# Pacing of the AdaLN modulation sums across the head-pair loop of the attention phase

A Trainium2 kernel in Tile, reviewed for correctness before it was run.

## The reference

~~~python
import jax, jax.numpy as jnp
from jax import lax
import numpy as np
D_MODEL = 1024
BATCH = 1
SEQ = 1024
DEPTH = 1
SSM_HEADS = 16
SSM_HEAD_DIM = 64
SSM_WIDTH = SSM_HEADS * SSM_HEAD_DIM
SSM_GROUPS = 2
SSM_STATE = 128
CONV_WIDTH = 4
CHUNK = 128
CONV_DIM = SSM_WIDTH + 2 * SSM_GROUPS * SSM_STATE
ATT_HEADS = 16
ATT_HEAD_DIM = 64
ATT_WIDTH = ATT_HEADS * ATT_HEAD_DIM
Q_BLOCK = 128
MIX_WIDTH = SSM_WIDTH + ATT_WIDTH
D_FF = 4 * D_MODEL
SPLITS = [SSM_WIDTH,
          SSM_WIDTH + CONV_DIM,
          SSM_WIDTH + CONV_DIM + SSM_HEADS,
          SSM_WIDTH + CONV_DIM + SSM_HEADS + ATT_WIDTH,
          SSM_WIDTH + CONV_DIM + SSM_HEADS + 2 * ATT_WIDTH,
          SSM_WIDTH + CONV_DIM + SSM_HEADS + 3 * ATT_WIDTH]
IN_COLS = SPLITS[-1] + ATT_HEADS
DEEPNORM_ALPHA = (2.0 * DEPTH) ** 0.25
DEEPNORM_BETA = (8.0 * DEPTH) ** -0.25
LN_EPS = 1e-5
RMS_EPS = 1e-5
kernel_name = "hymba_ssd_fox_deepnorm_adaln"
def layer_norm(x, g, b):
    xf = x.astype(jnp.float32)
    mu = jnp.mean(xf, axis=-1, keepdims=True)
    var = jnp.mean(jnp.square(xf - mu), axis=-1, keepdims=True)
    return ((xf - mu) * lax.rsqrt(var + LN_EPS) * g + b).astype(x.dtype)
def rms_norm(x, w):
    xf = x.astype(jnp.float32)
    return xf * lax.rsqrt(jnp.mean(xf * xf, axis=-1, keepdims=True) + RMS_EPS) * w
def causal_depthwise_conv(u, w, b):
    out = lax.conv_general_dilated(
        u, w[:, None, :].astype(u.dtype), window_strides=(1,),
        padding=[(CONV_WIDTH - 1, 0)], dimension_numbers=('NWC', 'WIO', 'NWC'),
        feature_group_count=u.shape[-1])
    return out + b
def segsum(a):
    cs = jnp.cumsum(a, axis=-1)
    diff = cs[..., :, None] - cs[..., None, :]
    t = a.shape[-1]
    mask = jnp.tril(jnp.ones((t, t), dtype=bool))
    return jnp.where(mask, diff, -jnp.inf)
def ssd_chunked(xh, dt, A, Bm, Cm):
    b, s, h, p = xh.shape
    g, n = Bm.shape[-2], Bm.shape[-1]
    e = h // g
    nc = s // CHUNK
    xc = (xh.astype(jnp.float32) * dt[..., None]).reshape(b, nc, CHUNK, g, e, p)
    Bc = Bm.astype(jnp.float32).reshape(b, nc, CHUNK, g, n)
    Cc = Cm.astype(jnp.float32).reshape(b, nc, CHUNK, g, n)
    a = (dt * A).reshape(b, nc, CHUNK, g, e).transpose(0, 3, 4, 1, 2)
    a_cs = jnp.cumsum(a, axis=-1)
    decay_in = jnp.exp(segsum(a))
    cb = jnp.einsum('bclgn,bcsgn->bgcls', Cc, Bc)
    scores = cb[:, :, None] * decay_in
    y_diag = jnp.einsum('bgecls,bcsgep->bclgep', scores, xc)
    decay_to_end = jnp.exp(a_cs[..., -1:] - a_cs).transpose(0, 3, 4, 1, 2)
    states = jnp.einsum('bclgn,bclgep->bcgepn', Bc, xc * decay_to_end[..., None])
    chunk_tot = jnp.pad(a_cs[..., -1], [(0, 0), (0, 0), (0, 0), (1, 0)])
    decay_chunk = jnp.exp(segsum(chunk_tot))
    states = jnp.concatenate([jnp.zeros_like(states[:, :1]), states], axis=1)
    new_states = jnp.einsum('bgezc,bcgepn->bzgepn', decay_chunk, states)
    prev_states = new_states[:, :-1]
    decay_out = jnp.exp(a_cs).transpose(0, 3, 4, 1, 2)
    y_off = jnp.einsum('bclgn,bcgepn->bclgep', Cc, prev_states) * decay_out[..., None]
    return (y_diag + y_off).reshape(b, s, h, p)
def forgetting_attention(q, k, v, log_f):
    s, d = q.shape[1], q.shape[-1]
    scale = d ** -0.5
    cum = jnp.cumsum(log_f, axis=1).transpose(0, 2, 1)
    outs = []
    for i in range(s // Q_BLOCK):
        q0, q1 = i * Q_BLOCK, (i + 1) * Q_BLOCK
        logits = jnp.einsum('bqhd,bkhd->bhqk', q[:, q0:q1], k[:, :q1],
                            preferred_element_type=jnp.float32) * scale
        logits = logits + (cum[:, :, q0:q1, None] - cum[:, :, None, :q1])
        mask = jnp.arange(q0, q1)[:, None] >= jnp.arange(q1)[None, :]
        logits = jnp.where(mask, logits, -jnp.inf)
        probs = jax.nn.softmax(logits, axis=-1)
        outs.append(jnp.einsum('bhqk,bkhd->bqhd', probs.astype(v.dtype), v[:, :q1]))
    return jnp.concatenate(outs, axis=1)
def hybrid_mixer(h, w_in, conv_w, conv_b, dt_bias, a_log, d_skip, ssm_norm_w, f_bias,
                 attn_norm_w, w_out):
    b, s, _ = h.shape
    proj = jnp.einsum('bsd,dk->bsk', h, w_in)
    z, xbc, dt_raw, q, k, v, f_raw = jnp.split(proj, SPLITS, axis=-1)
    xbc = jax.nn.silu(causal_depthwise_conv(xbc, conv_w, conv_b))
    xs, Bm, Cm = jnp.split(xbc, [SSM_WIDTH, SSM_WIDTH + SSM_GROUPS * SSM_STATE], axis=-1)
    xs = xs.reshape(b, s, SSM_HEADS, SSM_HEAD_DIM)
    Bm = Bm.reshape(b, s, SSM_GROUPS, SSM_STATE)
    Cm = Cm.reshape(b, s, SSM_GROUPS, SSM_STATE)
    dt = jax.nn.softplus(dt_raw.astype(jnp.float32) + dt_bias)
    A = -jnp.exp(a_log.astype(jnp.float32))
    y = ssd_chunked(xs, dt, A, Bm, Cm) + d_skip[:, None] * xs
    y_ssm = rms_norm(y.reshape(b, s, SSM_WIDTH) * jax.nn.silu(z), ssm_norm_w)
    q = q.reshape(b, s, ATT_HEADS, ATT_HEAD_DIM)
    k = k.reshape(b, s, ATT_HEADS, ATT_HEAD_DIM)
    v = v.reshape(b, s, ATT_HEADS, ATT_HEAD_DIM)
    log_f = jax.nn.log_sigmoid(f_raw.astype(jnp.float32) + f_bias)
    y_att = forgetting_attention(q, k, v, log_f).reshape(b, s, ATT_WIDTH)
    y_att = rms_norm(y_att, attn_norm_w)
    y_mix = jnp.concatenate([y_ssm, y_att.astype(y_ssm.dtype)], axis=-1)
    return jnp.einsum('bsk,kd->bsd', y_mix.astype(h.dtype), w_out)
def setup_inputs(seed: int = 0) -> dict:
    key = jax.random.key(seed)
    ks = jax.random.split(key, 24)
    f32 = jnp.float32
    nrm = lambda k, shape, s: jax.random.normal(k, shape, f32) * s
    dt0 = jnp.exp(jax.random.uniform(ks[6], (DEPTH, SSM_HEADS), f32,
                                     np.log(1e-3).astype(np.float32), np.log(1e-1).astype(np.float32)))
    return {
        "x": nrm(ks[0], (BATCH, SEQ, D_MODEL), 1.0),
        "c": nrm(ks[1], (BATCH, D_MODEL), 1.0),
        "w_ada": nrm(ks[2], (DEPTH, D_MODEL, 6 * D_MODEL), 0.5 * D_MODEL ** -0.5),
        "b_ada": nrm(ks[3], (DEPTH, 6 * D_MODEL), 0.01),
        "w_in": nrm(ks[4], (DEPTH, D_MODEL, IN_COLS), D_MODEL ** -0.5),
        "conv_w": nrm(ks[5], (DEPTH, CONV_WIDTH, CONV_DIM), CONV_WIDTH ** -0.5),
        "conv_b": nrm(ks[7], (DEPTH, CONV_DIM), 0.01),
        "dt_bias": dt0 + jnp.log(-jnp.expm1(-dt0)),
        "a_log": jnp.log(jax.random.uniform(ks[8], (DEPTH, SSM_HEADS), f32, 1.0, 16.0)),
        "d_skip": 1.0 + nrm(ks[9], (DEPTH, SSM_HEADS), 0.1),
        "ssm_norm_w": 1.0 + nrm(ks[10], (DEPTH, SSM_WIDTH), 0.05),
        "f_bias": jax.random.uniform(ks[11], (DEPTH, ATT_HEADS), f32, 1.0, 4.0),
        "attn_norm_w": 1.0 + nrm(ks[12], (DEPTH, ATT_WIDTH), 0.05),
        "w_out": nrm(ks[13], (DEPTH, MIX_WIDTH, D_MODEL), DEEPNORM_BETA * MIX_WIDTH ** -0.5),
        "ln1_g": 1.0 + nrm(ks[14], (DEPTH, D_MODEL), 0.05),
        "ln1_b": nrm(ks[15], (DEPTH, D_MODEL), 0.01),
        "w_ff_in": nrm(ks[16], (DEPTH, D_MODEL, D_FF), D_MODEL ** -0.5),
        "w_ff_out": nrm(ks[17], (DEPTH, D_FF, D_MODEL), DEEPNORM_BETA * D_FF ** -0.5),
        "ln2_g": 1.0 + nrm(ks[18], (DEPTH, D_MODEL), 0.05),
        "ln2_b": nrm(ks[19], (DEPTH, D_MODEL), 0.01),
    }
def reference(x, c, w_ada, b_ada, w_in, conv_w, conv_b, dt_bias, a_log, d_skip, ssm_norm_w,
              f_bias, attn_norm_w, w_out, ln1_g, ln1_b, w_ff_in, w_ff_out, ln2_g, ln2_b):
    c_act = jax.nn.silu(c)
    for l in range(DEPTH):
        mod = jnp.einsum('bd,de->be', c_act, w_ada[l]) + b_ada[l]
        sh1, sc1, g1, sh2, sc2, g2 = [m[:, None, :] for m in jnp.split(mod, 6, axis=-1)]
        h = x * (1.0 + sc1) + sh1
        y = hybrid_mixer(h, w_in[l], conv_w[l], conv_b[l], dt_bias[l], a_log[l], d_skip[l],
                         ssm_norm_w[l], f_bias[l], attn_norm_w[l], w_out[l])
        x = layer_norm(DEEPNORM_ALPHA * x + (1.0 + g1) * y, ln1_g[l], ln1_b[l])
        h = x * (1.0 + sc2) + sh2
        ff = jnp.einsum('bsf,fd->bsd',
                        jnp.square(jax.nn.relu(jnp.einsum('bsd,df->bsf', h, w_ff_in[l]))),
                        w_ff_out[l])
        x = layer_norm(DEEPNORM_ALPHA * x + (1.0 + g2) * ff, ln2_g[l], ln2_b[l])
    return x
_drawn_inputs = setup_inputs
def setup_inputs(seed=0):
    import zlib
    import numpy as np
    out = dict(_drawn_inputs(seed))
    spreads = {}
    factors = {'b_ada': 3.593,
     'conv_b': 8.0,
     'ssm_norm_w': 3.402,
     'attn_norm_w': 3.369,
     'ln1_b': 5.587,
     'ln2_b': 5.694}
    for name, (base, spread) in spreads.items():
        noise = np.random.default_rng([zlib.crc32(name.encode()), seed]).standard_normal(out[name].shape)
        drawn = base * np.exp(spread * noise) if base else spread * noise
        out[name] = __import__('jax').numpy.asarray(drawn.astype(out[name].dtype))
    for name, factor in factors.items():
        out[name] = (out[name] * factor).astype(out[name].dtype)
    return out
~~~

## The kernel before

This version produced NaN or inf:

~~~text
NonfiniteError: grow2_6390 has 65536 nan elements, 50%
~~~

~~~python
from contextlib import ExitStack, contextmanager
import concourse.bass as bass
import concourse.tile as tile
from concourse import mybir
from concourse.masks import make_identity
from concourse._compat import with_exitstack
F32 = mybir.dt.float32
F32R = mybir.dt.float32r
BF16 = mybir.dt.bfloat16
AF = mybir.ActivationFunctionType
ALU = mybir.AluOpType
PSUM = bass.MemoryType.PSUM
DRAM = bass.MemoryType.DRAM
P = 128
D = 1024
T = 1024
KT = D // P
TB = T // P
NH = 16
NPAIR = 8
NF = 32
ALPHA = 2.0 ** 0.25
LN_EPS = 1e-5
RMS_EPS = 1e-5
NEG = -1.0e30
TAPS = None
@with_exitstack
def layer_kernel(ctx, tc, x, xT, c, w_ada, b_ada_t, b_ada, w_in, w_dtf, conv_w, conv_b, dtf_bias,
                 a_log, d_skip, norm_w, w_out, ln1_t, ln_rows, w1, w2, out):
    nc = tc.nc
    def tap(name, t):
        if TAPS is not None and name in TAPS:
            shape = list(t.shape)
            o = nc.dram_tensor(f"tap_{name}", shape, F32, kind="ExternalOutput").ap()
            nc.sync.dma_start(out=o, in_=t)
    cst = ctx.enter_context(tc.tile_pool(name="cst", bufs=1))
    sb = ctx.enter_context(tc.tile_pool(name="sb", bufs=1))
    sm = ctx.enter_context(tc.tile_pool(name="sm", bufs=4))
    ps = ctx.enter_context(tc.tile_pool(name="ps", bufs=1, space=PSUM))
    dr = ctx.enter_context(tc.tile_pool(name="dr", bufs=1, space=DRAM))
    SLOTS = {"hx": 8, "qk": 8, "v": 4, "w": 3, "raw": 2, "P": 5, "pt": 4, "cum": 2, "misc": 3}
    def T4(tag, name, dt=F32, shape=(P, 1024)):
        return sb.tile(list(shape), dt, name=name, tag=tag, bufs=SLOTS[tag])
    def R4(tag, name, shape=(P, 1024)):
        return T4(tag, name, F32R, shape)
    PB = {"mm": 1, "S": 2, "t": 2, "o": 1}
    def PT(tag, name, shape=(P, 512), dt=F32):
        return ps.tile(list(shape), dt, name=name, tag=tag, bufs=PB[tag])
    def mm(o, l, r, start, stop):
        nc.tensor.matmul(o, l, r, start=start, stop=stop)
    def load(o, i):
        return nc.sync.dma_start(out=o, in_=i)
    store = load
    @contextmanager
    def after(ins):
        with tc.issue_after(ins.ins):
            yield
    def split(raw, hi, lo, hi_eng="pool", scale=None, lo_eng="dve"):
        if scale is None:
            if hi_eng == "pool":
                nc.gpsimd.tensor_scalar(hi, raw, 1.0, 1.0, op0=ALU.mult, op1=ALU.mult)
            elif hi_eng == "act":
                nc.scalar.copy(hi, raw)
            else:
                nc.vector.tensor_copy(hi, raw)
            eng = nc.vector if lo_eng == "dve" else nc.gpsimd
            eng.tensor_tensor(lo, raw, hi.bitcast(F32), op=ALU.subtract)
        else:
            nc.scalar.activation(hi, raw, AF.Copy, scale=scale)
            nc.vector.scalar_tensor_tensor(lo, raw, scale, hi.bitcast(F32), op0=ALU.mult, op1=ALU.subtract)
    identf = cst.tile([P, P], F32, name="identf")
    make_identity(nc, identf)
    identb = cst.tile([P, P], BF16, name="identb")
    nc.vector.tensor_copy(identb, identf)
    ones = cst.tile([P, P], F32, name="ones")
    nc.vector.memset(ones, 1.0)
    tri = cst.tile([P, P], F32, name="tri")
    nc.gpsimd.affine_select(tri, ones, pattern=[[1, P]], compare_op=ALU.is_ge, fill=0.0, base=0,
                            channel_multiplier=-1)
    maskf = cst.tile([P, P], F32, name="maskf")
    nc.vector.memset(maskf, 0.0)
    nc.gpsimd.affine_select(maskf, maskf, pattern=[[-1, P]], compare_op=ALU.is_ge, fill=NEG, base=0,
                            channel_multiplier=1)
    maskb = cst.tile([P, P], BF16, name="maskb")
    nc.vector.tensor_copy(maskb, maskf)
    mhalf = cst.tile([P, 8], F32, name="mhalf")
    nc.vector.memset(mhalf, -0.5)
    sgn = cst.tile([P, 32], F32, name="sgn")
    nc.vector.memset(sgn[:, :16], 1.0)
    nc.vector.memset(sgn[:, 16:], -1.0)
    c_sb = cst.tile([P, KT], F32, name="c_sb")
    load(c_sb, c)
    c_act = cst.tile([P, KT], F32, name="c_act")
    nc.scalar.activation(c_act, c_sb, AF.Silu)
    b_t = cst.tile([P, 48], F32, name="b_t")
    load(b_t, b_ada_t)
    SH1, SC1, G1, SH2, SC2, G2 = range(6)
    mod_t = cst.tile([P, 6, KT], F32, name="mod_t")
    def ada_sum(sec, j, tag, name):
        raw = T4(tag, "raw_ada", shape=(P, KT, P))
        load(raw, w_ada[sec * 8 + j])
        nc.gpsimd.tensor_tensor(raw, raw, c_act.unsqueeze(2).broadcast_to([P, KT, P]), op=ALU.mult)
        red = sb.tile([P, P], F32, name="ada_red", tag="q2", bufs=4)
        nc.vector.tensor_reduce(red, raw.rearrange("p k c -> p c k"), axis=mybir.AxisListType.X, op=ALU.add)
        return red
    hT = []
    ADA_TAGS = ["P"] * 5 + ["pt"] * 4 + ["cum"] * 2 + ["P"] * 5
    def h_tile(j):
        pst = PT("t", "ada_ps", (P, 2))
        mm(pst[:, 0:1], ada_sum(SC1, j, ADA_TAGS[2 * j], "r"), ones[:, 0:1], True, True)
        mm(pst[:, 1:2], ada_sum(SH1, j, ADA_TAGS[2 * j + 1], "r"), ones[:, 0:1], True, True)
        nc.vector.scalar_tensor_tensor(mod_t[:, SC1, j:j + 1], pst[:, 0:1], 1.0, b_t[:, 8 + j:9 + j],
                                       op0=ALU.add, op1=ALU.add)
        nc.vector.tensor_tensor(mod_t[:, SH1, j:j + 1], pst[:, 1:2], b_t[:, j:j + 1], op=ALU.add)
        xt = T4("v", "xt")
        load(xt, xT[j * P:(j + 1) * P, :])
        nc.scalar.activation(xt, xt, AF.Identity, scale=mod_t[:, SC1, j:j + 1], bias=mod_t[:, SH1, j:j + 1])
        t = sb.tile([P, 2, T], F32R, name="h_hl", tag="hx", bufs=SLOTS["hx"])
        split(xt, t[:, 0, :], t[:, 1, :], "act")
        hT.append((t[:, 0, :], t[:, 1, :]))
    g_rows = {}
    gsum = {}
    def ada_rest(sec, j):
        red = ada_sum(sec, j, "raw", "r")
        yield
        pst = PT("mm", "adar_ps", (P, P))
        if sec in (G1, G2):
            mm(pst, ones, red, True, True)
            if j == 0:
                gsum[sec] = dr.tile([P, 1024], F32, name=f"grow{sec}")
            g = sb.tile([P, P], F32, name="ada_g", tag="q2", bufs=4)
            nc.vector.tensor_copy(g, pst)
            load(gsum[sec][:, j * P:(j + 1) * P], g)
        else:
            mm(pst[:, 0:1], red, ones[:, 0:1], True, True)
            nc.vector.tensor_tensor(mod_t[:, sec, j:j + 1], pst[:, 0:1], b_t[:, sec * 8 + j:sec * 8 + j + 1], op=ALU.add)
    rest = [(s, j) for s in (SC2, SH2, G2, G1) for j in range(8)]
    pend = []
    def ada_some(n):
        for g in pend:
            next(g, None)
        pend.clear()
        for _ in range(min(n, len(rest))):
            g = ada_rest(*rest.pop(0))
            next(g)
            pend.append(g)
    def w_prep(src, hi_eng="pool", tag="w"):
        raw = T4("raw", "raw_w", shape=(P, KT, P))
        ld = load(raw, src)
        w = []
        for kh in range(2):
            t = R4(tag, "w_hl", (P, 2, 4, P))
            split(raw[:, kh * 4:kh * 4 + 4, :], t[:, 0], t[:, 1], hi_eng)
            w.append(t)
        return w, ld
    def wk_(w, k):
        return w[k // 4][:, 0, k % 4, :], w[k // 4][:, 1, k % 4, :]
    def proj(w, half, M=P, o=None, tag="mm", ks=range(KT)):
        if o is None:
            o = PT(tag, "mm_ps")
        ts = slice(half * 512, half * 512 + 512)
        for k in ks:
            whi, wlo = wk_(w, k)
            mm(o[:M], whi, hT[k][0][:, ts], k == 0, False)
            mm(o[:M], whi, hT[k][1][:, ts], False, False)
            mm(o[:M], wlo, hT[k][0][:, ts], False, k == KT - 1)
        return o
    h_tile(0)
    cw = cst.tile([P, 12, 4], F32, name="cw")
    load(cw, conv_w)
    cb_ = cst.tile([P, 12], F32, name="cb_")
    load(cb_, conv_b)
    dsk = cst.tile([P, 8], F32, name="dsk")
    load(dsk, d_skip)
    nw = cst.tile([P, 16], F32, name="nw")
    load(nw, norm_w)
    l1t = cst.tile([P, 16], F32, name="l1t")
    load(l1t, ln1_t)
    dtfb = cst.tile([P, 32], F32, name="dtfb")
    load(dtfb, dtf_bias.partition_broadcast(P))
    alog = cst.tile([P, 16], F32, name="alog")
    load(alog, a_log.partition_broadcast(P))
    dtf_w = T4("misc", "dtf_w", shape=(P, KT, 32))
    load(dtf_w, w_dtf)
    dtf_t = R4("misc", "dtf_hl", (P, 2, KT, 32))
    split(dtf_w, dtf_t[:, 0], dtf_t[:, 1], "dve")
    ZI, XI, QI, KI, VI = 0, 8, 20, 28, 36
    w_first = [w_prep(w_in[XI + 8], "dve")[0]]
    for j in range(1, KT):
        h_tile(j)
    dtf_raw = T4("misc", "dtf_raw")
    for half in range(2):
        o = proj([dtf_t[:, :, 0:4, :], dtf_t[:, :, 4:8, :]], half, 32, tag=("mm", "o")[half])
        nc.vector.tensor_copy(dtf_raw[:32, half * 512:half * 512 + 512], o[:32])
    tp = PT("t", "t_ps", (P, 8, 32))
    for b in range(TB):
        nc.tensor.transpose(tp[:, b, :], dtf_raw[:32, b * P:(b + 1) * P], identf[:32, :32])
    dtn = cst.tile([P, 8, 32], F32, name="dtn")
    nc.vector.tensor_tensor(dtn, tp, dtfb.unsqueeze(1).broadcast_to([P, 8, 32]), op=ALU.add)
    nc.vector.tensor_tensor(dtn, dtn, sgn.unsqueeze(1).broadcast_to([P, 8, 32]), op=ALU.mult)
    wk = T4("misc", "wk", shape=(P, 4, 256))
    u, s_, s2, q_ = (wk[:, i, :] for i in range(4))
    av = dtn.rearrange("p a b -> p (a b)")
    nc.vector.scalar_tensor_tensor(u, av, -1.0, av, op0=ALU.mult, op1=ALU.min)
    nc.scalar.activation(u, u, AF.Exp)
    nc.vector.tensor_scalar(s_, u, 2.0, None, op0=ALU.add)
    nc.vector.reciprocal(s_, s_)
    nc.vector.tensor_tensor(s_, s_, u, op=ALU.mult)
    nc.vector.tensor_tensor(s2, s_, s_, op=ALU.mult)
    nc.vector.tensor_scalar(q_, s2, 1.0 / 15.0, None, op0=ALU.mult)
    for n in (13, 11, 9, 7, 5, 3):
        nc.vector.scalar_tensor_tensor(q_, q_, 1.0 / n, s2, op0=ALU.add, op1=ALU.mult)
    nc.vector.scalar_tensor_tensor(q_, q_, 1.0, s_, op0=ALU.add, op1=ALU.mult)
    nc.vector.tensor_scalar(u, av, 0.0, None, op0=ALU.max)
    nc.vector.scalar_tensor_tensor(av, q_, 2.0, u, op0=ALU.mult, op1=ALU.add)
    an = cst.tile([P, 16], F32, name="an")
    nc.scalar.activation(an, alog, AF.Exp)
    al = cst.tile([P, 8, 32], F32, name="al")
    nc.vector.tensor_scalar(an, an, -1.0, None, op0=ALU.mult)
    nc.vector.tensor_tensor(al[:, :, :16], dtn[:, :, :16], an.unsqueeze(1).broadcast_to([P, 8, 16]), op=ALU.mult)
    nc.vector.tensor_copy(al[:, :, 16:], dtn[:, :, 16:])
    csp = PT("t", "cs_ps", (P, 8, 32))
    mm(csp.rearrange("p a b -> p (a b)"), tri, al.rearrange("p a b -> p (a b)"), True, True)
    ttp = PT("o", "tt_ps", (P, 8, 32))
    mm(ttp.rearrange("p a b -> p (a b)"), ones, al.rearrange("p a b -> p (a b)"), True, True)
    cs = cst.tile([P, 8, 32], F32, name="cs")
    tot = cst.tile([P, 8, 32], F32, name="tot")
    nc.vector.tensor_copy(tot, ttp)
    nc.vector.tensor_copy(cs, csp)
    off = cst.tile([P, 8, 16], F32, name="off")
    nc.vector.tensor_copy(off[:, 0, :], tot[:, 0, 16:])
    for b in range(1, 7):
        nc.vector.tensor_tensor(off[:, b, :], off[:, b - 1, :], tot[:, b, 16:], op=ALU.add)
    nc.vector.tensor_tensor(cs[:, 1:, 16:], cs[:, 1:, 16:], off[:, 0:7, :], op=ALU.add)
    dte = cst.tile([P, 8, 16], F32, name="dte")
    nc.vector.tensor_tensor(dte, tot[:, :, :16], cs[:, :, :16], op=ALU.subtract)
    nc.scalar.activation(dte, dte, AF.Exp)
    etot = cst.tile([P, 8, 16], F32, name="etot")
    nc.scalar.activation(etot, tot[:, :, :16], AF.Exp)
    rows = T4("misc", "rows")
    for hb in range(2):
        rp = PT("t", "r_ps")
        for b in range(4):
            nc.tensor.transpose(rp[:32, b * P:(b + 1) * P], cs[:, hb * 4 + b, :], identf)
        nc.vector.tensor_copy(rows[:32, hb * 512:hb * 512 + 512], rp[:32])
    rowd = dr.tile([32, T], F32, name="rowd")
    load(rowd, rows[:32])
    def conv_tile(i, utag, atag, w=None, pst=None):
        if w is None:
            w, _ = w_prep(w_in[XI + i])
        u = T4(utag, "conv_u")
        a = T4(atag, "conv_a")
        for half in range(2):
            hs = slice(half * 512, half * 512 + 512)
            o = proj(w, half, o=None if pst is None else pst[:, hs], tag=("mm", "o")[half])
            nc.scalar.copy(u[:, hs], o)
            nc.scalar.activation(a[:, hs], o, AF.Identity, bias=cb_[:, i:i + 1], scale=cw[:, i, 3:4])
        for tapi in (2, 1, 0):
            s = 3 - tapi
            nc.vector.scalar_tensor_tensor(a[:, s:], u[:, :T - s], cw[:, i, tapi:tapi + 1], a[:, s:],
                                           op0=ALU.mult, op1=ALU.add)
        nc.scalar.activation(a, a, AF.Silu)
        return a
    def z_tile(i):
        w, _ = w_prep(w_in[ZI + i])
        z = T4("qk", "z_s")
        for half in range(2):
            o = proj(w, half, tag=("mm", "o")[half])
            nc.scalar.activation(z[:, half * 512:half * 512 + 512], o, AF.Silu)
        return z
    persist = ["P", "P", "P", "P", "P", "pt"]
    CT, BN, CBM = [], [], []
    def group_prep(g):
        wb = w_first[0] if g == 0 else None
        bT = conv_tile(8 + g, "qk", "qk", wb, PT("S", "b_ps", (P, 1024)) if g == 0 else None)
        cT = conv_tile(10 + g, "qk", persist[3 * g], None, PT("S", "c_ps", (P, 1024)) if g == 0 else None)
        bn = T4(persist[3 * g + 1], "b_nat", shape=(P, 8, P))
        cbm = T4(persist[3 * g + 2], "cbm", shape=(P, 8, P))
        btp = PT("S", "s2_ps", (P, 8, P))
        for b in range(8):
            nc.tensor.transpose(btp[:, b, :], bT[:, b * P:(b + 1) * P], identf)
        nc.scalar.copy(bn, btp)
        cbp = PT("S", "s2_ps", (P, 8, P))
        for b in range(8):
            mm(cbp[:, b, :], bT[:, b * P:(b + 1) * P], cT[:, b * P:(b + 1) * P], True, True)
        nc.vector.tensor_tensor(cbm, cbp, tri.unsqueeze(1).broadcast_to([P, 8, P]), op=ALU.mult)
        CT.append(cT)
        BN.append(bn)
        CBM.append(cbm)
    yd = dr.tile([16, P, T], F32, name="yd")
    def ssd(p, xs, z):
        g = p // 4
        h0 = 2 * p
        xp = PT("S", "s2_ps", (P, 8, P))
        for b in range(8):
            nc.tensor.transpose(xp[:, b, :], xs[:, b * P:(b + 1) * P], identf)
        xc = T4("qk", "xc", shape=(P, 8, 2, 64))
        xd = T4("qk", "xd", shape=(P, 8, 2, 64))
        nc.vector.tensor_tensor(xc, xp.rearrange("p c (h d) -> p c h d", h=2),
                                dtn[:, :, h0:h0 + 2].unsqueeze(3).broadcast_to([P, 8, 2, 64]), op=ALU.mult)
        nc.gpsimd.tensor_tensor(xd, xc, dte[:, :, h0:h0 + 2].unsqueeze(3).broadcast_to([P, 8, 2, 64]), op=ALU.mult)
        stp = PT("S", "s2_ps", (P, 8, P))
        for b in range(7):
            mm(stp[:, b, :], BN[g][:, b, :], xd[:, b, :, :].rearrange("p h d -> p (h d)"), True, True)
        pv = T4("pt", "prev", shape=(P, 8, P))
        nc.vector.memset(pv[:, 0, :], 0.0)
        for b in range(7):
            for h in range(2):
                hs = slice(h * 64, h * 64 + 64)
                nc.vector.scalar_tensor_tensor(pv[:, b + 1, hs], pv[:, b, hs], etot[:, b, h0 + h:h0 + h + 1],
                                               stp[:, b, hs], op0=ALU.mult, op1=ALU.add)
        ea = T4("misc", "ea")
        for h in range(2):
            load(ea[h * 64:h * 64 + 64, :], rowd[h0 + h:h0 + h + 1, :].broadcast_to([64, T]))
        nc.scalar.activation(ea, ea, AF.Exp)
        ydg = PT("S", "s2_ps", (P, 8, P))
        for h in range(2):
            ar = T4("cum", "arow", shape=(P, 8, P))
            load(ar.rearrange("p c l -> p (c l)"), rowd[h0 + h:h0 + h + 1, :].broadcast_to([P, T]))
            sc = T4("v", "scores", shape=(P, 8, P))
            nc.gpsimd.tensor_tensor(sc, ar, cs[:, :, h0 + h:h0 + h + 1].broadcast_to([P, 8, P]), op=ALU.subtract)
            nc.vector.tensor_scalar(sc, sc, 0.0, None, op0=ALU.min)
            nc.scalar.activation(sc, sc, AF.Exp)
            nc.vector.tensor_tensor(sc, sc, CBM[g], op=ALU.mult)
            for b in range(8):
                mm(ydg[h * 64:h * 64 + 64, b, :], xc[:, b, h, :], sc[:, b, :], True, True)
        yo = PT("S", "s2_ps", (P, 8, P))
        for b in range(8):
            mm(yo[:, b, :], pv[:, b, :], CT[g][:, b * P:(b + 1) * P], True, True)
        nc.vector.tensor_tensor(ea, yo.rearrange("p c d -> p (c d)"), ea, op=ALU.mult)
        nc.vector.tensor_tensor(ea, ydg.rearrange("p c d -> p (c d)"), ea, op=ALU.add)
        nc.vector.scalar_tensor_tensor(ea, xs, dsk[:, p:p + 1], ea, op0=ALU.mult, op1=ALU.add)
        if p == 0:
            tap("ssdy0", ea)
        nc.vector.tensor_tensor(ea, ea, z, op=ALU.mult)
        store(yd[p], ea)
    group_prep(0)
    xz = [(conv_tile(0, "qk", "qk"), z_tile(0))]
    for p in range(NPAIR):
        wn = w_prep(w_in[XI + p + 1])[0] if p + 1 < NPAIR else None
        ssd(p, *xz[p])
        if p + 1 < NPAIR:
            xz.append((conv_tile(p + 1, "qk", "qk", wn), z_tile(p + 1)))
        if p == 1:
            group_prep(1)
        ada_some(2)
    marks = {}
    def qkv(p, st):
        ws = [w_prep(w_in[QI + p])]
        for n, idx, scale in (("q", KI + p, 0.125), ("k", VI + p, 1.0), ("v", None, None)):
            w, _ = ws[-1]
            if idx is not None:
                ws.append(w_prep(w_in[idx]))
                marks["w"] = ws[-1][1]
                st[n] = ts = [R4("qk", f"{n}_st") for _ in range(2)]
            else:
                vT = T4("misc", "vT")
                st["v"] = []
            for half in range(2):
                hs = slice(half * 512, half * 512 + 512)
                o = PT("mm" if p or half else "o", "mm_ps")
                proj(w, half, o=o, ks=range(0, 4))
                yield
                proj(w, half, o=o, ks=range(4, 8))
                if idx is not None:
                    e = sm.tile([P, 512], F32, name="qk_e", tag="o_half", bufs=2)
                    nc.scalar.activation(e, o, AF.Copy, scale=scale)
                    for h in range(2):
                        mine = slice(h * 64, h * 64 + 64)
                        other = slice(64 - h * 64, 128 - h * 64)
                        t = ts[h]
                        nc.gpsimd.tensor_scalar(t[mine, hs], e[mine, :], 1.0, 1.0, op0=ALU.mult, op1=ALU.mult)
                        nc.vector.tensor_tensor(t[other, hs], e[mine, :], t[mine, hs].bitcast(F32), op=ALU.subtract)
                else:
                    nc.scalar.copy(vT[:, hs], o)
                yield
        for half in range(2):
            vt = R4("v", "v_s", (P, 4, 2, P))
            o = PT("t", "t_ps", (P, 4, 2, 64))
            for b in range(4):
                nc.tensor.transpose(o[:, b, :, :].rearrange("p h d -> p (h d)"),
                                    vT[:, (half * 4 + b) * P:(half * 4 + b + 1) * P], identf)
            nc.scalar.copy(vt[:, :, :, 0:64], o)
            nc.vector.tensor_tensor(vt[:, :, :, 64:128], o, vt[:, :, :, 0:64].bitcast(F32), op=ALU.subtract)
            st["v"].append(vt)
            yield
    def probs(st, h, g, cum):
        q1, k = st["q"][h], st["k"][h]
        q2 = st["q2"].pop((h, g))
        out = []
        for i in range(2):
            tb = 2 * g + i
            W = (tb + 1) * P
            if g >= 2:
                sp = PT("S", "s_ps", (P, 1024))
                pt = T4("P", "probs")[:, :W]
            elif i == 0:
                sp2 = PT("S", "s_ps", (P, 1024))
                pt2 = T4("P", "probs")
                sp, pt = sp2, pt2[:, :W]
            else:
                sp, pt = sp2[:, 512:], pt2[:, W - P:2 * W - P]
            for s0 in range(0, W, 512):
                s1 = min(W, s0 + 512)
                last = s1 == W
                mm(sp[:, s0:s1], q1[:, tb * P:(tb + 1) * P], k[:, s0:s1], True, False)
                mm(sp[:, s0:s1], q2[:, i * P:(i + 1) * P], k[:, s0:s1], False, not last)
                if last:
                    mm(sp[:, tb * P:W], identb, maskb, False, True)
            m = sm.tile([P, 4], F32, name="m", tag="m", bufs=6)
            nc.vector.tensor_tensor_reduce(out=pt, in0=sp[:, :W], in1=cum[:, :W], op0=ALU.add,
                                           op1=ALU.max, scale=1.0, scalar=-3.0e38, accum_out=m[:, 0:1])
            nc.vector.tensor_scalar(m[:, 1:2], m[:, 0:1], -1.0, None, op0=ALU.mult)
            nc.scalar.activation(pt, pt, AF.Exp, bias=m[:, 1:2], scale=1.0, accum_out=m[:, 2:3])
            nc.vector.reciprocal(m[:, 3:4], m[:, 2:3])
            nc.gpsimd.tensor_scalar(pt, pt, m[:, 3:4], 1.0, op0=ALU.mult, op1=ALU.mult)
            out.append(pt)
        return out
    def swap(st, h, g):
        q1 = st["q"][h]
        t0 = 2 * g * P
        q2 = sb.tile([P, 256], F32R, name="q2", tag="q2", bufs=4)
        store(q2[0:64, :].bitcast(F32), q1[64:128, t0:t0 + 256].bitcast(F32))
        store(q2[64:128, :].bitcast(F32), q1[0:64, t0:t0 + 256].bitcast(F32))
        st.setdefault("q2", {})[h, g] = q2
    def weigh(st, h, g, pts, og):
        for cc in range(g + 1):
            last = cc == g
            n = 384 if last else 512
            tp = PT("t", "t_ps")
            blocks = [(0, 0, 0), (0, 1, 128)] + ([(1, 1, 256)] if last else [(1, 0, 256), (1, 1, 384)])
            for sbi, ti, at in blocks:
                s = 2 * cc + sbi
                nc.tensor.transpose(tp[:, at:at + P], pts[ti][:, s * P:(s + 1) * P], identf)
            hl = R4("pt", "pt_hl", (P, 2, 512))
            nc.scalar.copy(hl[:, 0, :n], tp[:, :n])
            nc.vector.tensor_tensor(hl[:, 1, :n], tp[:, :n], hl[:, 0, :n].bitcast(F32), op=ALU.subtract)
            for sbi in range(2):
                s = 2 * cc + sbi
                lv = st["v"][s // 4][:, s % 4, h, :]
                for e in range(2):
                    if last and sbi == 1:
                        mm(og[:, 128:256], lv, hl[:, e, 256:384], False, e == 1)
                    else:
                        mm(og, lv, hl[:, e, sbi * 256:sbi * 256 + 256], cc == 0 and sbi == 0 and e == 0, False)
    def finish(p, g, o, yT):
        gs = slice(g * 256, g * 256 + 256)
        for h in range(2):
            mine = slice(h * 64, h * 64 + 64)
            other = slice(64 - h * 64, 128 - h * 64)
            ot = sm.tile([P, 256], F32, name="o_half", tag="o_2", bufs=2)
            nc.scalar.copy(ot[mine, :], o[other, h, :])
            nc.vector.tensor_tensor(yT[mine, gs], o[mine, h, :], ot[mine, :], op=ALU.add)
        if g == 3:
            if p == 0:
                tap("yatt0", yT)
            ld = store(yd[8 + p], yT)
            if p == NPAIR - 1:
                marks["last"] = ld
    def mod_row(sec, tag, name):
        g = T4(tag, name)
        bb = T4("v", "b_row")
        load(g, gsum[sec])
        load(bb, b_ada[sec * 1024:(sec + 1) * 1024].unsqueeze(0).broadcast_to([P, 1024]))
        nc.vector.scalar_tensor_tensor(g, g, 1.0, bb, op0=ALU.add, op1=ALU.add)
        return g
    def row(i, tag, name):
        r = T4(tag, name) if tag != "hx" else sb.tile([P, 1024], F32, name=name, tag="hx", bufs=SLOTS["hx"])
        load(r, ln_rows[i:i + 1, :].broadcast_to([P, 1024]))
        return r
    def wout_prep(k, tag):
        raw = T4("raw", "raw_o")
        load(raw, w_out[k * P:(k + 1) * P, :])
        if tag == "hx":
            t = sb.tile([P, 2, 1024], F32R, name="wo_hl", tag="hx", bufs=SLOTS["hx"])
            hi, lo = t[:, 0, :], t[:, 1, :]
        else:
            hi = R4(tag, "wo_hi")
            lo = R4(tag, "wo_lo")
        if k % 2:
            nc.gpsimd.tensor_scalar(raw, raw, nw[:, k:k + 1], 1.0, op0=ALU.mult, op1=ALU.mult)
            split(raw, hi, lo, "act", lo_eng="pool")
        else:
            split(raw, hi, lo, scale=nw[:, k:k + 1])
        return hi, lo
    def y_block(part, tb, rtag):
        raw = T4(rtag, "y_raw", shape=(P, KT, P))
        with after(marks["last"] if "last" in marks else marks["w"]):
            marks["y", part, tb] = load(raw, yd[part * 8:part * 8 + 8, :, tb * P:(tb + 1) * P].rearrange("k p t -> p k t"))
        parts = []
        for kh in range(2):
            t = R4("w" if "last" not in marks or (part, tb, kh) == (1, 0, 1) else "P", "y_hl", (P, 2, 4, P))
            split(raw[:, kh * 4:kh * 4 + 4, :], t[:, 0], t[:, 1], "act", lo_eng="pool" if part else "dve")
            parts.append(t)
        nc.scalar.activation(raw, raw, AF.Square)
        red = sb.tile([P, P], F32, name="sq_red", tag="q2", bufs=4)
        nc.vector.tensor_reduce(red, raw.rearrange("p k t -> p t k"), axis=mybir.AxisListType.X, op=ALU.add)
        return [parts, red]
    def y_rms(y):
        o = PT("S" if "last" in marks else "t", "rms_ps", (P, 2))
        mm(o[:, 0:1], y[1], ones[:, 0:1], True, True)
        r = sm.tile([P, 2], F32, name="r_rms", tag="r_rms", bufs=4)
        nc.vector.tensor_scalar(r[:, 0:1], o[:, 0:1], 1.0 / 1024.0, RMS_EPS, op0=ALU.mult, op1=ALU.add)
        nc.gpsimd.tensor_tensor(r[:, 1:2], r[:, 0:1], mhalf[:, 0:1], op=ALU.pow)
        y[1] = r[:, 1:2]
    def out_mm(o, y, wo, half, ks):
        ds = slice(half * 512, half * 512 + 512)
        for k in ks:
            yhi, ylo = y[0][k // 4][:, 0, k % 4, :], y[0][k // 4][:, 1, k % 4, :]
            mm(o, yhi, wo[k][0][:, ds], k == 0, False)
            mm(o, yhi, wo[k][1][:, ds], False, False)
            mm(o, ylo, wo[k][0][:, ds], False, k == KT - 1)
    u0d = dr.tile([TB, P, D], F32, name="u0d")
    def out_ssm(part1):
        y = y_block(0, 0, "raw")
        with after(marks["w"]):
            wo = [wout_prep(k, "hx") for k in range(KT)]
        yield
        y_rms(y)
        g1row = mod_row(G1, "v", "g1row")
        part1["g1row"] = g1row
        for tb in range(TB):
            u = T4("misc", "u0")
            nxt = None
            for half in range(2):
                ds = slice(half * 512, half * 512 + 512)
                if half == 0:
                    late = "last" in marks
                o = PT(("t", "t", "mm", "o")[(2 * tb + half) % 4] if late else "mm", "mm_ps")
                out_mm(o, y, wo, half, range(0, 4))
                yield
                if half == 0:
                    load(u, x[tb * P:(tb + 1) * P, :])
                    nxt = y_block(0, tb + 1, "raw") if tb + 1 < TB else None
                out_mm(o, y, wo, half, range(4, 8))
                if half == 1 and nxt is not None:
                    y_rms(nxt)
                e = sm.tile([P, 512], F32, name="o_e", tag="o_half", bufs=2)
                nc.vector.scalar_tensor_tensor(e, o, y[1], g1row[:, ds], op0=ALU.mult, op1=ALU.mult)
                nc.vector.scalar_tensor_tensor(u[:, ds], u[:, ds], ALPHA, e, op0=ALU.mult, op1=ALU.add)
                yield
            store(u0d[tb], u)
            y = nxt
            tags = ["qk"] * 4 + ["pt"] * 2 + ["v", "w"]
            if tb == 1:
                with after(marks["y", 0, 2]):
                    part1["wo"] = [wout_prep(8 + k, tags[k]) for k in range(2)]
            if "last" in marks and len(part1["wo"]) == 2:
                with after(marks["y", 0, tb + 1]):
                    part1["wo"] += [wout_prep(8 + k, tags[k]) for k in range(2, KT)]
            if tb == 5:
                part1["y"] = y_block(1, 0, "cum")
    PIECES = {p: (1, 1, 2, 3) for p in range(NPAIR)}
    PIECES[6] = (2, 2, 2, 1)
    PIECES[7] = (1, 1, 2, 3)
    part1 = {}
    sts = [dict() for _ in range(NPAIR)]
    for _ in qkv(0, sts[0]):
        pass
    units = [(p, g, h) for p in range(NPAIR) for g in range(4) for h in range(2)]
    cums = {}
    ys = {}
    def start(unit):
        p, g, h = unit
        if g == 0 and h == 0:
            for hh in range(2):
                cum = T4("cum", "cumrow")
                marks["cum"] = load(cum, rowd[16 + 2 * p + hh:17 + 2 * p + hh, :].broadcast_to([P, T]))
                cums[hh] = cum
            ys[p] = T4("misc", "y_attT")
        return probs(sts[p], h, g, cums[h])
    swap(sts[0], 0, 0)
    swap(sts[0], 1, 0)
    pts = start(units[0])
    fill = None
    ops = None
    for n, (p, g, h) in enumerate(units):
        if g == 0 and h == 0:
            fill = qkv(p + 1, sts[p + 1]) if p + 1 < NPAIR else fill
        if g == 3 and h == 1 and p + 1 < NPAIR:
            for _ in fill:
                pass
            if p == NPAIR - 2:
                fill = out_ssm(part1)
                next(fill)
        if n + 2 < len(units):
            p2, g2, h2_ = units[n + 2]
            swap(sts[p2], h2_, g2)
        nxt = start(units[n + 1]) if n + 1 < len(units) else None
        for _ in range(PIECES[p][g]):
            next(fill, None)
        if h == 0:
            ops = PT("o", "o_ps", (P, 2, 256))
        weigh(sts[p], h, g, pts, ops[:, h, :])
        if h == 1:
            finish(p, g, ops, ys[p])
            if g in (1, 3) or p == 7:
                ada_some(2 if p == 6 else 1)
        pts = nxt
    g2t = cst.tile([P, 8], F32, name="g2t")
    b2t = cst.tile([P, 8], F32, name="b2t")
    nc.vector.scalar_tensor_tensor(g2t, mod_t[:, SC2, :], 1.0, l1t[:, 0:8], op0=ALU.add, op1=ALU.mult)
    nc.vector.scalar_tensor_tensor(b2t, mod_t[:, SC2, :], 1.0, l1t[:, 8:16], op0=ALU.add, op1=ALU.mult)
    nc.vector.tensor_tensor(b2t, b2t, mod_t[:, SH2, :], op=ALU.add)
    def norm(u, o=None, act=False):
        st = sm.tile([P, 2, 6], F32, name="bn", tag="bn", bufs=2)
        mv = sm.tile([P, 4], F32, name="mv", tag="mv", bufs=2)
        for i in range(2):
            ds = slice(i * 512, i * 512 + 512)
            if o is not None:
                nc.vector.tensor_tensor(u[:, ds], u[:, ds], o[:, ds], op=ALU.add)
            nc.vector.bn_stats(st[:, i, :], u[:, ds])
        nc.vector.bn_aggr(mv[:, 0:2], st)
        nc.vector.tensor_scalar(mv[:, 2:3], mv[:, 1:2], LN_EPS, None, op0=ALU.add)
        nc.gpsimd.tensor_tensor(mv[:, 3:4], mv[:, 2:3], mhalf[:, 0:1], op=ALU.pow)
        if act:
            nc.vector.scalar_tensor_tensor(mv[:, 2:3], mv[:, 0:1], -1.0, mv[:, 3:4], op0=ALU.mult, op1=ALU.mult)
            nc.scalar.activation(u, u, AF.Identity, bias=mv[:, 2:3], scale=mv[:, 3:4])
        else:
            nc.vector.tensor_scalar(u, u, mv[:, 0:1], mv[:, 3:4], op0=ALU.subtract, op1=ALU.mult)
    for _ in fill:
        pass
    wo = part1["wo"]
    g1row = part1["g1row"]
    x2d = dr.tile([TB, P, D], F32, name="x2d")
    h2 = [[[sb.tile([P, 4, 512], F32R, name="h2_hl", tag="hx", bufs=SLOTS["hx"]) for _ in range(2)]
           for _ in range(2)] for _ in range(2)]
    def to_h2(tb, u):
        ts = slice(tb % 4 * P, (tb % 4 + 1) * P)
        for hb in range(2):
            tp = PT("S", "t_ps")
            ht = sm.tile([P, 4, P], F32, name="h2_t", tag="o_half", bufs=2)
            for b in range(4):
                k = hb * 4 + b
                nc.tensor.transpose(tp[:, b * P:(b + 1) * P], u[:, k * P:(k + 1) * P], identf)
            for b in range(4):
                k = hb * 4 + b
                nc.scalar.activation(ht[:, b, :], tp[:, b * P:(b + 1) * P], AF.Identity, bias=b2t[:, k:k + 1],
                                     scale=g2t[:, k:k + 1])
            hi, lo = h2[tb // 4][hb]
            split(ht, hi[:, :, ts], lo[:, :, ts], "act")
        store(x2d[tb], u)
    y = part1["y"]
    y_rms(y)
    before = None
    for tb in range(TB):
        ynext = y_block(1, tb + 1, "cum") if tb + 1 < TB else None
        u = T4("misc", "u1")
        load(u, u0d[tb])
        for half in range(2):
            ds = slice(half * 512, half * 512 + 512)
            o = PT(("mm", "o", "t", "t")[(2 * tb + half) % 4], "mm_ps")
            out_mm(o, y, wo, half, range(KT))
            if half == 1 and ynext is not None:
                y_rms(ynext)
            e = sm.tile([P, 512], F32, name="o_e", tag="o_half", bufs=2)
            nc.vector.scalar_tensor_tensor(e, o, y[1], g1row[:, ds], op0=ALU.mult, op1=ALU.mult)
            nc.vector.tensor_tensor(u[:, ds], u[:, ds], e, op=ALU.add)
        norm(u)
        if before is not None:
            to_h2(*before)
        before = (tb, u)
        y = ynext
    to_h2(*before)
    acctags = ["pt"] * 4 + ["P"] * 3 + ["cum"]
    acc = [None] * TB
    with after(marks["y", 1, 7]):
        g2row = mod_row(G2, "cum", "g2row")
    def ff1(f):
        with after(marks["y", 1, 7]):
            w, _ = w_prep(w1[f], tag=("w", "P")[f % 2])
        ahi = R4("qk", "a_hi")
        alo = R4("qk", "a_lo")
        for half in range(2):
            hs = slice(half * 512, half * 512 + 512)
            o = PT(("mm", "t", "o", "t")[(2 * f + half) % 4], "mm_ps")
            for k in range(KT):
                xhi, xlo = (t[:, k % 4, :] for t in h2[half][k // 4])
                whi, wlo = wk_(w, k)
                mm(o, whi, xhi, k == 0, False)
                mm(o, whi, xlo, False, False)
                mm(o, wlo, xhi, False, k == KT - 1)
            r = sm.tile([P, 512], F32, name="ffr", tag="o_half", bufs=2)
            nc.scalar.activation(r, o, AF.Relu)
            nc.gpsimd.tensor_tensor(r, r, r, op=ALU.mult)
            nc.scalar.copy(ahi[:, hs], r)
            nc.vector.tensor_tensor(alo[:, hs], r, ahi[:, hs].bitcast(F32), op=ALU.subtract)
        return ahi, alo
    def w2_prep(f, tag):
        raw = T4("raw", "raw_w2")
        with after(marks["y", 1, 7]):
            load(raw, w2[f * P:(f + 1) * P, :])
        nc.gpsimd.tensor_tensor(raw, raw, g2row, op=ALU.mult)
        hi = R4(tag, "w2_hi")
        lo = R4(tag, "w2_lo")
        split(raw, hi, lo, "act")
        return hi, lo
    groups = [2] * 14 + [4]
    f = 0
    for gi, gf in enumerate(groups):
        final = gi == len(groups) - 1
        a = []
        w = []
        for i in range(gf):
            a.append(ff1(f))
            w.append(w2_prep(f, "v" if i < 2 else "misc" if i == 2 else "w"))
            f += 1
        if final:
            with after(marks["y", 1, 7]):
                ln2g = row(2, "hx", "ln2g")
                ln2b = row(3, "hx", "ln2b")
        for tb in range(TB):
            ts = slice(tb * P, (tb + 1) * P)
            o = PT("S", "s_ps", (P, 1024))
            for half in range(2):
                ds = slice(half * 512, half * 512 + 512)
                for i in range(gf):
                    mm(o[:, ds], a[i][0][:, ts], w[i][0][:, ds], i == 0, False)
                    mm(o[:, ds], a[i][0][:, ts], w[i][1][:, ds], False, False)
                    mm(o[:, ds], a[i][1][:, ts], w[i][0][:, ds], False, i == gf - 1)
            u = acc[tb]
            if gi == 1 and tb == 0:
                with after(marks["y", 1, 7]):
                    ln1g = row(0, "misc", "ln1g")
                    ln1b = row(1, "misc", "ln1b")
                nc.gpsimd.tensor_scalar(ln1g, ln1g, ALPHA, 1.0, op0=ALU.mult, op1=ALU.mult)
                nc.gpsimd.tensor_scalar(ln1b, ln1b, ALPHA, 1.0, op0=ALU.mult, op1=ALU.mult)
            if gi == tb + 1:
                x2 = T4("misc", "x2")
                load(x2, x2d[tb])
                nc.gpsimd.tensor_tensor(x2, x2, ln1g, op=ALU.mult)
                nc.gpsimd.tensor_tensor(x2, x2, ln1b, op=ALU.add)
                nc.gpsimd.tensor_tensor(u, u, x2, op=ALU.add)
            if gi == 0:
                u = acc[tb] = T4(acctags[tb], "ffacc")
                nc.scalar.copy(u, o)
            elif not final:
                nc.vector.tensor_tensor(u, u, o, op=ALU.add)
            else:
                norm(u, o, act=True)
                for hf, eng in enumerate((nc.gpsimd, nc.vector)):
                    ds = slice(hf * 512, hf * 512 + 512)
                    eng.tensor_tensor(u[:, ds], u[:, ds], ln2g[:, ds], op=ALU.mult)
                    eng.tensor_tensor(u[:, ds], u[:, ds], ln2b[:, ds], op=ALU.add)
                    store(out[ts, ds], u[:, ds])
_OUTS = [((1024, 1024), "float32")]
def prepare(inputs):
    import numpy as np
    n = {k: np.asarray(v) for k, v in inputs.items()}
    cc = np.ascontiguousarray
    def cols(w, first, count):
        return w[:, first:first + count * 128].reshape(8, 128, count, 128).transpose(2, 1, 0, 3)
    x = n["x"][0]
    w_in = n["w_in"][0]
    zc, xb, dtc, qc = 0, 1024, 2560, 2576
    fc = qc + 3 * 1024
    order = np.concatenate([cols(w_in, zc, 8), cols(w_in, xb, 12), cols(w_in, qc, 24)], axis=0)
    w_dtf = np.concatenate([w_in[:, dtc:dtc + 16], w_in[:, fc:fc + 16]], axis=1)
    t8 = lambda v: v.reshape(-1, 128).T
    return {
        "x": cc(x),
        "xT": cc(x.T),
        "c": cc(t8(n["c"][0])),
        "w_ada": cc(cols(n["w_ada"][0], 0, 48)),
        "b_ada_t": cc(t8(n["b_ada"][0])),
        "b_ada": cc(n["b_ada"][0]),
        "w_in": cc(order),
        "w_dtf": cc(w_dtf.reshape(8, 128, 32).transpose(1, 0, 2)),
        "conv_w": cc(n["conv_w"][0].reshape(4, 12, 128).transpose(2, 1, 0)),
        "conv_b": cc(t8(n["conv_b"][0])),
        "dtf_bias": cc(np.concatenate([n["dt_bias"][0], n["f_bias"][0]])),
        "a_log": cc(n["a_log"][0]),
        "d_skip": cc(t8(np.repeat(n["d_skip"][0], 64))),
        "norm_w": cc(t8(np.concatenate([n["ssm_norm_w"][0], n["attn_norm_w"][0]]))),
        "w_out": cc(n["w_out"][0]),
        "ln1_t": cc(t8(np.concatenate([n["ln1_g"][0], n["ln1_b"][0]]))),
        "ln_rows": cc(np.stack([n["ln1_g"][0], n["ln1_b"][0], n["ln2_g"][0], n["ln2_b"][0]])),
        "w1": cc(cols(n["w_ff_in"][0], 0, 32)),
        "w2": cc(n["w_ff_out"][0]),
    }
def kernel(**inputs):
    import concourse.bacc as bacc
    from concourse.bass_utils import run_bass_kernel_spmd
    nc = bacc.Bacc("TRN2", target_bir_lowering=False, num_devices=1)
    laid = prepare(inputs)
    arrays, args = {}, []
    for name, a in laid.items():
        arrays[f"in_{name}_dram"] = a
        args.append(nc.dram_tensor(f"in_{name}_dram", a.shape, mybir.dt.from_np(a.dtype), kind="ExternalInput").ap())
    for i, (shape, dtype) in enumerate(_OUTS):
        args.append(nc.dram_tensor(f"out_{i}_dram", shape, F32, kind="ExternalOutput").ap())
    with tile.TileContext(nc, schedule_with_timeline_sim=True) as tc:
        layer_kernel(tc, *args)
    r = run_bass_kernel_spmd(nc, [arrays], core_ids=[0])
    return r.results[0]["out_0_dram"].reshape(1, 1024, 1024)
~~~

## The change

The AdaLN vectors that are not needed at the start (SC2, SH2, G2, G1) are computed in small pieces between the pairs of the SSD loop and between attention units. The change issues two pieces per call during the first two head pairs and one per call afterwards, where the sixth-index pair used to get the double dose. All 32 pieces should then be complete before the SSM half of the output projection reads the G1 gate row, and the last pairs are left with less filler work.

~~~diff
--- before.py
+++ after.py
@@ -594,9 +594,9 @@
         weigh(sts[p], h, g, pts, ops[:, h, :])
         if h == 1:
             finish(p, g, ops, ys[p])
             if g in (1, 3) or p == 7:
-                ada_some(2 if p == 6 else 1)
+                ada_some(2 if p in (0, 1) else 1)
         pts = nxt
     g2t = cst.tile([P, 8], F32, name="g2t")
     b2t = cst.tile([P, 8], F32, name="b2t")
     nc.vector.scalar_tensor_tensor(g2t, mod_t[:, SC2, :], 1.0, l1t[:, 0:8], op0=ALU.add, op1=ALU.mult)
~~~

## The check

The check is the build for the chip, then a run in the instruction-level simulator with its race detector on. The run must end, and the outputs must be finite and agree with the reference within bounds. The ways it can end:

A. it passes
B. a data race: two accesses to the same memory (SBUF, PSUM or DRAM) that nothing orders, a PSUM bank conflict among them
C. a semaphore race: a wait that different increments can meet, or an increment or clear that is not ordered with a wait and can change what the wait sees
D. deadlock or hang: instructions wait on each other for ever, whether the build finds the cycle, the simulator stops, or the run times out
E. NaN or inf turns up in an output or on the way
F. wrong values: finite, but they differ from the reference by more than the check allows
G. a read of memory that was never written or still holds another tile's data, or an access out of bounds
H. the build refuses the kernel: no space, an operand or instruction that the hardware rules do not allow, or a check of the builder such as low-precision accumulation
I. the chip stops the program with an error

## The review, before the run

**What changed.** Only the argument of `ada_some` in the attention loop changes. The 50% NaN in `grow2` fits four of eight G1 column blocks missing when `mod_row(G1, ...)` reads the row. The count must therefore be redone.

**Counts (highest risk).** `rest` has 32 entries, with G1 last at indices 24..31. `ada_some` first finishes `pend`, then starts n new entries, so an entry is stored one call after it starts.
- The SSD loop makes 8 calls of 2, giving 16 started and 14 finished.
- Old code: pairs 0..5 add 12, so 28 are started. The call at (6, g=1) finishes entry 27 and starts two more. That is exactly G1 blocks 0..3 stored, which matches the 50%.
- New code: pairs 0 and 1 add 4 each, so 24 are started. Pairs 2..5 add 2 each, so 32 are started at (5, g=3). The call at (6, g=1) finishes G1 block 7.

**Reader.** `out_ssm` is created at unit (6, 3, 1). Its first `next(fill)` stops before `mod_row`. `PIECES[6][3]` is 1, so the second `next` reaches `mod_row(G1, "v", "g1row")` in that unit. All eight stores into `gsum[G1]` precede it in program order, and Tile orders the DRAM read after them. `gsum[sec]` is created at `j == 0`, which is finished first. G2, SC2 and SH2 are complete even earlier.

**Tag `q2`, 4 slots (tightest place).** Two pending `ada_red` tiles now sit through pairs 0 and 1 beside the `swap` tiles.
- At `swap` for unit n+2, the live tiles are two reds, the tile of unit n+1 and the new one. That makes 4, which just fits.
- `probs` then consumes the tile of n+1.
- In `ada_some`, `mm(pst, ones, red)` frees a red before `ada_g` needs a slot, so the count stays at or below 4.
- The same load already occurs at the start of pair 0, with two reds left over from the SSD loop, and the old code had it at pair 6.
- At (6, 3, 1) no red is pending any more when `sq_red` arrives, so pressure there falls.

**PSUM tag `mm`, 1 slot.** If `adar_ps` is wanted while a `qkv` accumulation is split across a yield, it has to wait for that tile.
- With pieces (1,1,2,3), the call at g=1 comes after 4 yields. That is an even number, so the tile has been evacuated.
- Pair 6 with (2,2,2,1) is at 8 yields, also even.
- At g=3, h=1 the generator has been drained.
- Two `adar_ps` tiles in a row are each released by a copy or add.
- At (6, 3, 1) `out_ssm` leaves an `mm` tile open, but `ada_some` now has nothing to do.

**Tag `raw`, 2 slots.** Each `raw_ada` dies at its reduce. At (p, 1, 1) the k weights no longer wait for a `w` slot, and v is prepared afterwards (for pair 6, before). There is no cycle.

**Tag `v` at (6, 3, 1).** `g1row` and `b_row` wait for pair 6's two tiles, which `weigh` frees later. `weigh` needs neither `g1row` nor `b_row`. This is unchanged and the old version built with it.

**Races.** No manual semaphores are used, and Tile orders every tile access. The `issue_after` edges point only to instructions traced earlier.

**Shapes and numerics.** The gate blocks are `[P, P]` into `[:, j*P:(j+1)*P]`. A matmul with `ones` gives the column sum on every partition. The bias and the +1 are added once, in `mod_row`. Values do not depend on when a piece is issued.

**After the old failure point.** The old run never validated pair 7, the output projection or the feed-forward.
- The `out_ssm` generator has 33 yields. Sixteen are consumed by the end of pair 7, so it is inside tb=3.
- The rest drains with `marks["last"]` set, so `part1["wo"]` grows to 8 and `part1["y"]` is made at tb=5.
- `g2row` and the last `ffacc` take the two `cum` slots.
- No fault was found there.

**Least trusted place:** the `q2` slots during pairs 0 and 1, exactly full, followed by the tail that the earlier run did not validate.

A 87%, B 2%, C 1%, D 4%, E 2%, F 2%, G 1%, H 1%, I 0%

Forecast: A

## The result

The version passed the check.

## Why

**The count decides it.** `rest` lists 32 pieces in the order `(SC2, SH2, G2, G1)`, so the G1 blocks are entries 24 to 31. `ada_some` first finishes what is in `pend` and then starts new pieces, so a block is stored one call after its start.

The head-pair loop of the SSD part makes 8 calls of `ada_some(2)`: 16 started, 14 finished. In the attention loop, through pair 6, a call falls at `g in (1, 3)` with `h == 1`.
- Before: pairs 0 to 5 start 12, making 28. The call at (6, 1, 1) finishes entry 27 and starts 28 and 29. G1 blocks 0 to 3 are then stored.
- After: pairs 0 and 1 start 8, making 24. Pairs 2 to 5 start 8 more, so entry 31 starts at (5, 3, 1) and finishes at (6, 1, 1).

**The reader.** `out_ssm` is created at (6, 3, 1). The one step of `PIECES[6][3]` carries it to `g1row = mod_row(G1, "v", "g1row")`, ahead of that unit's own `ada_some`. In the earlier version the calls that would have stored blocks 4 to 7 therefore came later in the code. Tile orders accesses in the order in which the code makes them, so the read did not wait for those stores. Four of eight blocks missing is 65536 of 131072 elements, exactly "grow2_6390 has 65536 nan elements, 50%". `grow2` is G1, because `G1` is 2. The new version passes, which agrees with the account.

**There is no slack.** With `p in (0,)`, 30 pieces would be started by (5, 3, 1). Blocks 6 and 7 would miss the read, giving 25% NaN (not run). One piece fewer than now would lose one block (not run).

**Slots of tag `q2`.** At `swap(sts[p2], h2_, g2)` two pending `ada_red` tiles, the tile of unit n+1 and the new one fill the four slots. `probs` then uses up the tile of unit n+1. `mm(pst, ones, red, True, True)` is the last reader of a red and precedes `nc.vector.tensor_copy(g, pst)`, the first write of `ada_g`. The earlier version already carried two reds from the SSD loop into pair 0 and got as far as a numeric failure.

**The single `mm` bank.** `adar_ps` needs it while `qkv` may hold it across a `yield`. At (p, 1, 1) four steps have been taken, or eight for pair 6. Both are even, so the accumulator has been copied out. At g = 3, h = 1 `for _ in fill:` has emptied the generator. At (6, 3, 1) `out_ssm` leaves an `mm` tile open, but now nothing is pending there. The earlier version still had two pieces pending at that point and built.

**Other readers.** `g2t`, `b2t` and `g2row` are made after the attention loop, so SC2, SH2 and G2 were complete in both versions.

**Not settled.** The runs do not show what this placement of the extra pieces costs in time. The slot accounts are counted from the code; only the build and the pass back them.

## On a chip

Had a G1 block still been missing, the simulator's NaN fill would have exposed it; nothing shown says what a chip would find in those DRAM bytes.

## The review in hindsight

The forecast was right. The deciding step was the full recount: "32 are started at (5, g=3). The call at (6, g=1) finishes G1 block 7", set against the read at (6, 3, 1). Applying the same count to the earlier version and recovering its 50% checked the method before it was trusted.

Two details are loose. The review says the two pending reds sit "through pairs 0 and 1"; those started at (1, 3, 1) stay until the call at (2, 1, 1), so the full `q2` load lasts half a pair longer. The slot count is the same there, so nothing changes in the verdict.

It also put the least trust in `q2` and the tail, and did not say that the main count has no slack at all: one piece fewer, and the last block of G1 is stored after it is read.

## What to carry to other kernels

When work is dealt out in pieces by generators, count both starts and finishes up to the exact point where the result is read; a piece that finishes one call late needs its start one call earlier. Automatic ordering follows code order, so a read placed before some of its producers gets whatever the memory then holds (here, unwritten bytes) and is not made to wait for them. Use an earlier failure's exact size to test the count, and after moving such work recount the slots of every tag it shares.
